# Staggered start offsets for the hi/lo weight rings and a padded row pitch for the split activation buffer

A Trainium2 kernel in raw Bass, reviewed for correctness before it was run.

## The reference

~~~python
import math
import jax, jax.numpy as jnp
from jax import lax
import numpy as np
D_MODEL = 2048
BATCH = 1
SEQ = 256
DEPTH = 1
CHUNK = 64
HEAD_DIM = 64
T5_HEADS = 16
A_HEADS = T5_HEADS
A_KV_HEADS = 2
A_WINDOW_CHUNKS = 2
A_WIDTH = A_HEADS * HEAD_DIM
B_HEADS = T5_HEADS
B_WIDTH = B_HEADS * HEAD_DIM
B_LATENT = 256
IDX_HEADS = 8
IDX_DIM = 64
TOPK_MAX = 256
B_QBLOCK = 128
C_HEADS = 16
C_WIDTH = C_HEADS * HEAD_DIM
C_PREV_CHUNKS = 8
C_REL_MAX = 256
C_REL_SIZE = CHUNK + C_REL_MAX
T5_PAST_BUCKETS = 24
T5_FUT_BUCKETS = 8
T5_BUCKETS = T5_PAST_BUCKETS + T5_FUT_BUCKETS
T5_PAST_EXACT = 12
T5_FUT_EXACT = 4
T5_MAX_DIST = 128
RMS_EPS = 1e-6
NEG = -1e30
PROJ_SIZES = (
    A_WIDTH, A_KV_HEADS * HEAD_DIM, A_KV_HEADS * HEAD_DIM, A_WIDTH,
    B_WIDTH, B_LATENT, IDX_HEADS * IDX_DIM, IDX_DIM, IDX_HEADS, B_WIDTH,
    C_WIDTH, C_WIDTH, C_WIDTH, C_WIDTH,
    D_MODEL, D_MODEL, D_MODEL,
)
PROJ_COLS = sum(PROJ_SIZES)
kernel_name = "hybrid_chunk_causal_swa_dsa_chunkattn"
def _rmsnorm(x, g):
    xf = x.astype(jnp.float32)
    y = xf * lax.rsqrt(jnp.mean(xf * xf, axis=-1, keepdims=True) + RMS_EPS)
    return (y * g.astype(jnp.float32)).astype(x.dtype)
def _split_cols(p):
    offs = np.cumsum(PROJ_SIZES)[:-1].tolist()
    return jnp.split(p, offs, axis=-1)
def _log_bucket(d, n, exact, max_dist):
    d = jnp.maximum(d, 0)
    df = jnp.maximum(d, 1).astype(jnp.float32)
    large = exact + (jnp.log(df / exact) / math.log(max_dist / exact) * (n - exact)).astype(jnp.int32)
    return jnp.where(d < exact, d, jnp.minimum(large, n - 1))
def _t5_bucket(rel):
    past = _log_bucket(-rel, T5_PAST_BUCKETS, T5_PAST_EXACT, T5_MAX_DIST)
    fut = T5_PAST_BUCKETS + _log_bucket(rel - 1, T5_FUT_BUCKETS, T5_FUT_EXACT, CHUNK)
    return jnp.where(rel > 0, fut, past)
def _band_chunks(t):
    parts = []
    for j in range(A_WINDOW_CHUNKS - 1, 0, -1):
        parts.append(jnp.pad(t[:, :-j], ((0, 0), (j, 0)) + ((0, 0),) * (t.ndim - 2)))
    parts.append(t)
    return jnp.concatenate(parts, axis=2)
def _mixer_a(q, k, v, sink, t5_bias):
    b, s = q.shape[:2]
    nc = s // CHUNK
    grp = A_HEADS // A_KV_HEADS
    w = A_WINDOW_CHUNKS * CHUNK
    q = q.reshape(b, nc, CHUNK, A_KV_HEADS, grp, HEAD_DIM)
    kb = _band_chunks(k.reshape(b, nc, CHUNK, A_KV_HEADS, HEAD_DIM))
    vb = _band_chunks(v.reshape(b, nc, CHUNK, A_KV_HEADS, HEAD_DIM))
    logits = jnp.einsum("bnqgrd,bnkgd->bngrqk", q, kb).astype(jnp.float32) * HEAD_DIM ** -0.5
    qi = jnp.arange(CHUNK, dtype=jnp.int32)
    key_off = jnp.arange(w, dtype=jnp.int32) - (A_WINDOW_CHUNKS - 1) * CHUNK
    rel = key_off[None, :] - qi[:, None]
    bias = t5_bias[:, _t5_bucket(rel)].astype(jnp.float32).reshape(A_KV_HEADS, grp, CHUNK, w)
    valid = (jnp.arange(nc, dtype=jnp.int32)[:, None] * CHUNK + key_off[None, :]) >= 0
    logits = jnp.where(valid[None, :, None, None, None, :], logits + bias, NEG)
    sink_l = sink.astype(jnp.float32).reshape(A_KV_HEADS, grp)[None, None, :, :, None, None]
    m = jnp.maximum(jnp.max(logits, axis=-1, keepdims=True), sink_l)
    p = jnp.exp(logits - m)
    probs = p / (jnp.sum(p, axis=-1, keepdims=True) + jnp.exp(sink_l - m))
    out = jnp.einsum("bngrqk,bnkgd->bnqgrd", probs.astype(vb.dtype), vb)
    return out.reshape(b, s, A_WIDTH)
def _mixer_b(q, ckv, iq, ik, iw, w_uk, w_uv, t5_bias):
    b, s = q.shape[:2]
    nb = s // B_QBLOCK
    k_sel = min(TOPK_MAX, s // 4)
    qs = q.reshape(b, nb, B_QBLOCK, B_HEADS, HEAD_DIM).swapaxes(0, 1)
    iqs = iq.reshape(b, nb, B_QBLOCK, IDX_HEADS, IDX_DIM).swapaxes(0, 1)
    iws = iw.reshape(b, nb, B_QBLOCK, IDX_HEADS).swapaxes(0, 1)
    tpos = jnp.arange(s, dtype=jnp.int32).reshape(nb, B_QBLOCK)
    key_chunk = jnp.arange(s, dtype=jnp.int32) // CHUNK
    def block(args):
        qb, iqb, iwb, tb = args
        rel_h = jax.nn.relu(jnp.einsum("bqhd,bsd->bqhs", iqb, ik).astype(jnp.float32) * IDX_DIM ** -0.5)
        score = jnp.einsum("bqh,bqhs->bqs", iwb.astype(jnp.float32), rel_h) * IDX_HEADS ** -0.5
        adm = key_chunk[None, :] <= (tb // CHUNK)[:, None]
        score = jnp.where(adm[None], score, NEG)
        _, idx = lax.top_k(score, k_sel)
        c_sel = jax.vmap(lambda c, i: c[i])(ckv, idx)
        q_lat = jnp.einsum("bqhd,hdc->bqhc", qb, w_uk)
        logits = jnp.einsum("bqhc,bqkc->bhqk", q_lat, c_sel).astype(jnp.float32) * HEAD_DIM ** -0.5
        rel = idx - tb[None, :, None]
        bias = jnp.moveaxis(jnp.take(t5_bias, _t5_bucket(rel), axis=1), 0, 1).astype(jnp.float32)
        valid = (idx // CHUNK) <= (tb // CHUNK)[None, :, None]
        logits = jnp.where(valid[:, None], logits + bias, NEG)
        p = jax.nn.softmax(logits, axis=-1).astype(c_sel.dtype)
        o_lat = jnp.einsum("bhqk,bqkc->bqhc", p, c_sel)
        return jnp.einsum("bqhc,hcd->bqhd", o_lat, w_uv)
    out = lax.map(block, (qs, iqs, iws, tpos))
    return out.swapaxes(0, 1).reshape(b, s, B_WIDTH)
def _mixer_c(q, k, v, rel_table):
    b, s = q.shape[:2]
    nc = s // CHUNK
    pad = C_PREV_CHUNKS * CHUNK
    band = pad + CHUNK
    q = q.reshape(b, s, C_HEADS, HEAD_DIM)
    k_pad = jnp.pad(k.reshape(b, s, C_HEADS, HEAD_DIM), ((0, 0), (pad, 0), (0, 0), (0, 0)))
    v_pad = jnp.pad(v.reshape(b, s, C_HEADS, HEAD_DIM), ((0, 0), (pad, 0), (0, 0), (0, 0)))
    qi = jnp.arange(CHUNK, dtype=jnp.int32)
    ki = jnp.arange(band, dtype=jnp.int32)
    dist = pad + qi[:, None] - ki[None, :]
    bias = rel_table[:, jnp.clip(dist, -(CHUNK - 1), C_REL_MAX) + CHUNK - 1].astype(jnp.float32)
    def chunk(n):
        qn = lax.dynamic_slice_in_dim(q, n * CHUNK, CHUNK, axis=1)
        kn = lax.dynamic_slice_in_dim(k_pad, n * CHUNK, band, axis=1)
        vn = lax.dynamic_slice_in_dim(v_pad, n * CHUNK, band, axis=1)
        logits = jnp.einsum("bqhd,bkhd->bhqk", qn, kn).astype(jnp.float32) * HEAD_DIM ** -0.5 + bias
        valid = n * CHUNK - pad + ki >= 0
        logits = jnp.where(valid, logits, NEG)
        p = jax.nn.softmax(logits, axis=-1).astype(vn.dtype)
        return jnp.einsum("bhqk,bkhd->bqhd", p, vn)
    out = lax.map(chunk, jnp.arange(nc, dtype=jnp.int32))
    return jnp.moveaxis(out, 0, 1).reshape(b, s, C_WIDTH)
def setup_inputs(seed: int = 0) -> dict:
    key = jax.random.key(seed)
    ks = jax.random.split(key, 14)
    f32 = jnp.float32
    nrm = lambda k, shape, scale: jax.random.normal(k, shape, f32) * scale
    return {
        "x": nrm(ks[0], (BATCH, SEQ, D_MODEL), 1.0),
        "ln_g": 1.0 + nrm(ks[1], (DEPTH, D_MODEL), 0.02),
        "w_in": nrm(ks[2], (DEPTH, D_MODEL, PROJ_COLS), D_MODEL ** -0.5),
        "ckv_g": 1.0 + nrm(ks[3], (DEPTH, B_LATENT), 0.02),
        "w_uk": nrm(ks[4], (DEPTH, B_HEADS, HEAD_DIM, B_LATENT), B_LATENT ** -0.5),
        "w_uv": nrm(ks[5], (DEPTH, B_HEADS, B_LATENT, HEAD_DIM), B_LATENT ** -0.5),
        "sink": nrm(ks[6], (DEPTH, A_HEADS), 0.5),
        "c_rel_bias": nrm(ks[7], (DEPTH, C_HEADS, C_REL_SIZE), 0.2),
        "t5_bias": nrm(ks[8], (T5_HEADS, T5_BUCKETS), 0.2),
        "w_pa": nrm(ks[9], (DEPTH, A_WIDTH, D_MODEL), A_WIDTH ** -0.5),
        "w_pb": nrm(ks[10], (DEPTH, B_WIDTH, D_MODEL), B_WIDTH ** -0.5),
        "w_pc": nrm(ks[11], (DEPTH, C_WIDTH, D_MODEL), C_WIDTH ** -0.5),
        "w_o": nrm(ks[12], (DEPTH, D_MODEL, D_MODEL), D_MODEL ** -0.5),
        "final_g": 1.0 + nrm(ks[13], (D_MODEL,), 0.02),
    }
def reference(x, ln_g, w_in, ckv_g, w_uk, w_uv, sink, c_rel_bias, t5_bias, w_pa, w_pb, w_pc, w_o, final_g):
    for l in range(DEPTH):
        h = _rmsnorm(x, ln_g[l])
        (qa, ka, va, za, qb, ckv, iq, ik, iw, zb, qc, kc, vc, zc, ga, gb, gc) = _split_cols(h @ w_in[l])
        ckv = _rmsnorm(ckv, ckv_g[l])
        ya = _mixer_a(qa, ka, va, sink[l], t5_bias) * jax.nn.silu(za)
        yb = _mixer_b(qb, ckv, iq, ik, iw, w_uk[l], w_uv[l], t5_bias) * jax.nn.silu(zb)
        yc = _mixer_c(qc, kc, vc, c_rel_bias[l]) * jax.nn.silu(zc)
        merged = (jax.nn.sigmoid(ga) * (ya @ w_pa[l])
                  + jax.nn.sigmoid(gb) * (yb @ w_pb[l])
                  + jax.nn.sigmoid(gc) * (yc @ w_pc[l]))
        x = x + merged @ w_o[l]
    return _rmsnorm(x, final_g)
_drawn_inputs = setup_inputs
def setup_inputs(seed=0):
    import zlib
    import numpy as np
    out = dict(_drawn_inputs(seed))
    spreads = {}
    factors = {'ln_g': 5.729,
     'ckv_g': 8.0,
     'sink': 8.0,
     'c_rel_bias': 6.318,
     't5_bias': 4.189,
     'final_g': 2.779}
    for name, (base, spread) in spreads.items():
        noise = np.random.default_rng([zlib.crc32(name.encode()), seed]).standard_normal(out[name].shape)
        drawn = base * np.exp(spread * noise) if base else spread * noise
        out[name] = __import__('jax').numpy.asarray(drawn.astype(out[name].dtype))
    for name, factor in factors.items():
        out[name] = (out[name] * factor).astype(out[name].dtype)
    return out
~~~

## The kernel before

This version passed the check below.

Parts that the change does not touch are left out, as marked.

~~~python
import math
from contextlib import ExitStack
import numpy as np
import concourse.bass as bass
from concourse import mybir
from concourse.alu_op_type import AluOpType as ALU
F32 = mybir.dt.float32
F32R = mybir.dt.float32r
ACT = mybir.ActivationFunctionType
P = 128
SEQ, D = 256, 2048
NT = SEQ // P
KT = D // P
HD = 64
BW = 1024
LAT = 256
IH = 8
CH = 512
EPS, NEG = 1e-6, -1e30
TAKEN = -3e38
SROW = 3 * P
NPAIR = 24
SIZES = dict(qa=1024, ka=128, va=128, za=1024, qb=1024, ckv=256, iq=512, ik=64, iw=8, zb=1024,
             qc=1024, kc=1024, vc=1024, zc=1024, ga=2048, gb=2048, gc=2048)
COL = dict(zip(SIZES, np.cumsum([0] + list(SIZES.values())[:-1]).tolist()))
NS = 4
# ... lines 27 to 34 left out
PRODUCTS = {"11 22": ((2, 0), (4, 1)), "21 12": ((5, 0),), "U1 U3": ((3, 0), (6, 1)), "U2 U4": ((0, 0), (1, 1)),
# ... lines 36 to 38 left out
CHUNKS = ([("kvc", 0, 0), ("v", 0, 0), ("v", 0, 1), ("iq", 0, 0), ("ka", 0, 0)] + quarters("q", 0)
# ... lines 40 to 43 left out
KINDS = [k for k, _, _ in CHUNKS]
PIECES = [{"uk": 1, "uv": 1, "kvc": 8, "iq": 8, "v": 8, "g": 8, "o": 8}.get(k, 4) if k != "G" else len(group_pieces(b, u)) for k, b, u in CHUNKS]
FIRST = np.cumsum([0] + PIECES).tolist()
NPIECE = FIRST[-1]
AT = {key: c for c, key in enumerate(CHUNKS)}
END = {key: FIRST[c + 1] for key, c in AT.items()}
PART = {FIRST[c] + j: (c, j, part, i) for c, k in enumerate(KINDS) if k == "G" for j, (part, i) in enumerate(group_pieces(*CHUNKS[c][1:]))}
USES = {c: [(j, n) for j, (part, _) in enumerate(group_pieces(*CHUNKS[c][1:])) for n, _ in PRODUCTS[part]]
        for c, k in enumerate(KINDS) if k == "G"}
LAST_SUM = {c: max(j for j, n in USES[c] if n == 0) for c in USES}
SUMS = [g for g in range(NPIECE) if g in PART and PART[g][2] == "U1 U3"]
LOADED = [g for g in range(NPIECE) if g not in PART or PART[g][2][0] != "U"]
RAW_OF = {g: d for d, g in enumerate(LOADED)}
P_MUL = {c: 2 * sum(KINDS[k] == "P" and CHUNKS[k][1] > 0 and KINDS[k + 1] != "G" for k in range(c))
         for c in range(len(CHUNKS))}
COPIED = ("kvc", "v", "uv")
SUMMED = ("q", "k", "uk", "ka")
KIND_OF = [k for k, n in zip(KINDS, PIECES) for _ in range(n)]
KW = 456
WIDTHS = dict(kvc=2 * KW, ka=512, uk=512)
BLOCKS = dict(iq=4, ka=1, q=2, k=2, uk=2, z=2)
LEAD = 2
IDX_AT = (3, 6)
IDX_PAIR = {4: 0, 5: 1, 7: 2, 8: 3}
RING = 4
RAWS = 6
YT_AT = (12, 6, 6)
WARM = 8
HELD = 6
def slots():
    for i in range(-1, 7):
        yield i, FIRST[AT["q", 1, 0]] + 2 + 5 * (i + 1)
    for i in range(7, 24):
        yield i, FIRST[AT["k", 0, 0]] + 6 + 7 * ((i - 7) // 2) + 5 * (i % 2 == 0)
SLOT_G = dict(slots())
SLOT_AT = {g: i for i, g in SLOT_G.items()}
def narrow_first():
    found = set()
    for g in range(1, NPIECE):
        if g not in FIRST and KIND_OF[g] in BLOCKS and (g - 1 not in found or g - 1 in SLOT_AT):
            found.add(g)
    return found
NARROW_FIRST = narrow_first()
def acts_before(c):
    return sum(k in COPIED for k in KINDS[:c])
def dves_before(c):
    return sum(k in COPIED + SUMMED + ("iq", "z", "P") for k in KINDS[:c])
def sums_before(c):
    return sum(BLOCKS.get(k, 0) for k in KINDS[:c])
def tanhs_before(c):
    return sum(4 if k == "G" else 2 * (k in "zg") for k in KINDS[:c])
def sums_of(c):
    return KINDS[:c].count("G")
def base(c):
    return 2 * ((c - sums_of(c)) % 2)
def tanhs_z(c):
    return 2 * sum(k == "z" for k in KINDS[:c])
def bucket(rel):
    f = np.float32
    def log_bucket(d, n, exact, most):
        if d < exact:
            return max(d, 0)
        x = np.log(f(d) / f(exact)) / f(math.log(most / exact)) * f(n - exact)
        return min(exact + int(x), n - 1)
    return 24 + log_bucket(rel - 1, 8, 4, 64) if rel > 0 else log_bucket(-rel, 24, 12, 128)
def hybrid_trunk(nc, x, x_t, w_s, bias, ckv_g, sink, final_g, out):
    x_v = x[0].rearrange("(t p) n -> p t n", p=P)
    out_v = out[0].rearrange("(t p) n -> p t n", p=P)
    with ExitStack() as ctx:
        def sb(name, shape, dt=F32):
            return ctx.enter_context(nc.sbuf_tensor(name, shape, dt))
        def sem(name):
            return ctx.enter_context(nc.semaphore(name))
        raw = sb("raw", [P, RAWS, 1024])
        w_hi = sb("w_hi", [P, RING, 1024], F32R)
        w_lo = sb("w_lo", [P, RING, 1024], F32R)
        hT = sb("hT", [P, KT, 2, SEQ], F32R)
        ybuf = sb("ybuf", [P, KT, SEQ], F32R)
        merged = sb("merged", [P, NT * D])
        big = sb("big", [P, 16 + 8 * BW])
        gate = sb("gate", [P, NT, CH])
        best8 = sb("best8", [P, NT, 8])
        ident = sb("ident", [P, P])
        ones = sb("ones", [P, P])
        rstd_row = sb("rstd_row", [P, SEQ])
        rstd_diag = sb("rstd_diag", [P, NT, P])
        ssq_x = sb("ssq_x", [P, NT, 2])
        ssq = sb("ssq", [P, NT])
        sinks = sb("sinks", [P, 48])
        neg_sinks = sb("neg_sinks", [P, 48])
        top = sb("top", [P, 4, NT])
        neg_top = sb("neg_top", [P, 4, NT])
        sink_arg = sb("sink_arg", [P, 4, NT])
        sink_exp = sb("sink_exp", [P, 4, NT])
        expsum = sb("expsum", [P, 4, NT])
        denom = sb("denom", [P, 4, NT])
        r_denom = sb("r_denom", [P, 4, NT])
        ssq_c = sb("ssq_c", [P, NT])
        ssq_o = sb("ssq_o", [P, NT, 5])
        ssq_f = sb("ssq_f", [P, NT])
        mean_f = sb("mean_f", [P, NT])
        mean_h = sb("mean_h", [P, NT])
        mean_sq = sb("mean_sq", [P, 3, NT])
        rstd = sb("rstd", [P, 3, NT])
        fence = sb("fence", [P, 3])
        spare = sb("spare", [P, 1])
        neg_half = sb("neg_half", [P, NT])
        with ExitStack() as attention:
            def early_sb(name, shape):
                return attention.enter_context(nc.sbuf_tensor(name, shape, F32))
            k_b = early_sb("k_b", [P, 8, SEQ])
            v_b = early_sb("v_b", [P, NT, BW])
            silu = early_sb("silu", [P, 2, SEQ])
            kT_a = early_sb("kT_a", [P, 2, SEQ])
            v_a = early_sb("v_a", [P, NT, 2 * HD])
            scores = early_sb("scores", [P, 4, SROW])
            probsT = early_sb("probsT", [P, 4, SROW])
            bias_t = early_sb("bias_t", [P, 2, 2, SROW])
            work = early_sb("work", [P, SROW])
            causal = early_sb("causal", [P, SROW])
            chosen = early_sb("chosen", [P, SROW])
        s_hi = sb("s_hi", [P, NS, 2, 2, P], F32R)
        s_lo = sb("s_lo", [P, NS, 2, 2, P], F32R)
        usum = sb("usum", [P, 2, 2, 1024])
        fin_g = sb("fin_g", [P, D])[:, :]
        h_hi, h_lo = hT[:, :, 0, :], hT[:, :, 1, :]
        y_hi, y_lo = ybuf[:, 0:8, :], ybuf[:, 8:16, :]
        u_hi = ybuf
        u_lo = h_lo
        ln_gT = big[:, 0:KT]
        blocks = big[:, 16:16 + 8 * BW]
        qT = [merged[:, 0:2 * BW].rearrange("p (m s) -> p m s", m=8),
              blocks[:, 0:2 * BW].rearrange("p (m s) -> p m s", m=8),
              blocks[:, 2 * BW:4 * BW].rearrange("p (m s) -> p m s", m=8)]
        kT_c = blocks[:, 4 * BW:6 * BW].rearrange("p (m s) -> p m s", m=8)
        v_c = blocks[:, 6 * BW:8 * BW].rearrange("p (t n) -> p t n", t=NT)
        x_res = blocks[:, 0:4 * BW].rearrange("p (t n) -> p t n", t=NT)
        out_rows = blocks[:, 4 * BW:8 * BW].rearrange("p (t n) -> p t n", t=NT)
        merged_v = merged[:, :].rearrange("p (t n) -> p t n", t=NT)
        ckvT = ybuf[:, 0:4, :].rearrange("p (c s) n -> p c s n", s=2)
        ckvT_hi, ckvT_lo = ckvT[:, :, 0, :], ckvT[:, :, 1, :]
        x_rows = merged[:, :].rearrange("p (t n) -> p t n", t=NT)
        early = k_b[:, :, :].rearrange("p m s -> p (m s)")
        ckv = early[:, 0:512].rearrange("p (t c) -> p t c", t=NT)
        ckvg = early[:, 512:768]
        ik = early[:, 768:1024].rearrange("p (t n) -> p t n", t=NT)
        ikT = early[:, 1536:1792]
        iw = early[:, 1792:1808].rearrange("p (t h) -> p t h", t=NT)
        iqT = v_b[:, 0, :].rearrange("p (b s) -> p b s", b=4)
        h_sum = blocks[:, 4 * BW:4 * BW + 512 * NS].rearrange("p (n k t s) -> p n k t s", n=NS, k=2, t=2)
# ... lines 194 to 196 left out
        bank = [ctx.enter_context(nc.psum_tensor(f"bank{n}", [P, CH], F32)) for n in range(8)]
# ... lines 198 to 207 left out
        stored = sem("stored")
        hi_half = sem("hi_half")
        lo_half = sem("lo_half")
        hi_ready = sem("hi_ready")
        lo_ready = sem("lo_ready")
        used = sem("used")
        act_evac = sem("act_evac")
# ... lines 215 to 268 left out
        norm_ready = sem("norm_ready")
        pT_ready = sem("pT_ready")
        pT0_copied = sem("pT0_copied")
        pT1_copied = sem("pT1_copied")
        pv_ready = sem("pv_ready")
        o_ready = sem("o_ready")
        y_ready = sem("y_ready")
        yT_hi = sem("yT_hi")
        yT_lo = sem("yT_lo")
        mT_ready = sem("mT_ready")
        mT_hi = sem("mT_hi")
        mT_lo = sem("mT_lo")
        sq_ready = sem("sq_ready")
        sum_ready = sem("sum_ready")
        gained = sem("gained")
        normed = sem("normed")
        by_act = sem("by_act")
        row0_done = sem("row0_done")
        part_sum = sem("part_sum")
        part_mean = sem("part_mean")
        def halves(g):
            if g >= NPIECE - 2:
                k = 8 * (g - NPIECE + 2)
                return [ybuf[:, n:n + 4, :].rearrange("p k s -> p (k s)") for n in (k, k + 4)]
            return [w[:, g % RING, 0:width(g)] for w in (w_hi, w_lo)]
        def source(g):
            if g in RAW_OF:
                return raw[:, RAW_OF[g] % RAWS, 0:width(g)]
            n = PART[g][2] == "U2 U4"
            return usum[:, SUMS.index(g - n) % 2, int(n), :]
        def wait_source(eng, g):
            if g in RAW_OF:
                eng.wait_ge(raw_in[RAW_OF[g] % RAWS], 16 * (RAW_OF[g] // RAWS + 1))
            else:
                if PART[g][2] == "U1 U3":
                    eng.wait_ge(u_first, SUMS.index(g) + 1)
                else:
                    eng.wait_ge(u_sum, 2 * SUMS.index(g - 1) + 2)
        def gate_of(c):
            n = CHUNKS[c][2]
            return gx.rearrange("p (t n) s -> p n t s", t=2)[:, n % 2, :, :]
        def wait(eng, s, value):
            if value > 0:
                eng.wait_ge(s, value)
        def width(g):
            if g in PART and PART[g][2] == "21 12":
                return CH
            return WIDTHS.get(KIND_OF[g], 1024)
        def k_rows(p):
# ... lines 318 to 336 left out
        def _(sp):
            def load(g):
                if g not in RAW_OF:
                    return
                d = RAW_OF[g]
                n = 1024 if g in PART else width(g)
                if d >= RAWS:
                    last = LOADED[d - RAWS]
                    sp.wait_ge(lo_ready, last + 1)
                    if last in PART and PART[last][2] in ("11 22", "21 12"):
                        sp.wait_ge(u_sum, 2 * sum(k <= last + 2 for k in SUMS))
                sp.dma_start(raw[:, d % RAWS, 0:n], w_s[d, :, 0:n]).then_inc(raw_in[d % RAWS], 16)
            def load_bias(p):
                wait(sp, biased, 4 * (p - 1))
# ... lines 351 to 355 left out
            for j in range(8):
# ... lines 357 to 359 left out
                if j < 2:
                    sp.dma_start(raw[:, j, 0:KW], w_s[j, :, 0:KW]).then_inc(raw_half[j], 16)
                    sp.dma_start(raw[:, j, KW:2 * KW], w_s[j, :, KW:2 * KW]).then_inc(raw_in[j], 16)
                else:
                    load(j)
# ... lines 365 to 386 left out
        def _(pool):
            def rms(n, src, width, count):
                pool.wait_ge(ssq_ready, count)
                nc.gpsimd.tensor_scalar(mean_sq[:, n, :], src, 1.0 / width, EPS, ALU.mult, ALU.add
                                        ).then_inc(mean_ready, 1)
                pool.wait_ge(mean_ready, n + 1)
# ... lines 393 to 419 left out
        def _(sc):
            def hi(g):
                if g >= NPIECE:
                    return
                wait_source(sc, g)
                wait(sc, used, END["P", 2, 3] if g >= NPIECE - 2 else g - RING + 1)
                nc.scalar.activation(halves(g)[0], source(g), ACT.Copy).then_inc(hi_ready, 1)
            def attend(g):
                if g - 1 in SLOT_AT:
                    q, odd = divmod(SLOT_AT[g - 1], 2)
                    if not odd:
                        for h in (1, 3):
                            sc.wait_ge(pT_ready, 4 * q + h + 1)
                            wait(sc, pv_ready, q)
                            nc.scalar.activation(probsT[:, h, :], bank[4 + h][:, 0:SROW], ACT.Copy
                                                 ).then_inc(pT1_copied, 1)
                    elif q >= 0:
                        sc.wait_ge(pv_ready, q + 1)
                        sc.wait_ge(scored, min(q + 2, NPAIR // 2))
                        for p in (2 * q, 2 * q + 1):
                            for t in range(NT):
                                nc.scalar.activation(qT[p // 8][:, p % 8, P * t:P * (t + 1)],
                                                     bank[4 + 2 * (p % 2) + t][:, SROW:CH], ACT.Copy, scale=0.25
                                                     ).then_inc(o_ready, 1)
                for e in range(2):
# ... lines 445 to 455 left out
            def uT_group(j):
                sc.wait_ge(xT_in[j], 16)
                for kt in (2 * j, 2 * j + 1):
                    nc.scalar.activation(u_hi[:, kt, :], x_cols(kt), ACT.Copy, scale=ln_gT[:, kt:kt + 1]
                                         ).then_inc(uT_hi, 1)
            def hT_group(k):
                for kt in range(4 * k, 4 * k + 4):
                    sc.wait_ge(x_scaled, kt + 1)
                    nc.scalar.activation(h_hi[:, kt, :], x_cols(kt), ACT.Copy).then_inc(hT_hi, 1)
            def scaled(dst, src):
                return nc.scalar.activation(dst, src, ACT.Copy, scale=rstd[:, 0, 0:1])
            def carry(c, n, scale=1.0):
                sc.wait_ge(used, FIRST[c + 1])
                nc.scalar.activation(gate[:, n % 2, SEQ:CH] if KINDS[c] != "iq" else gate[:, n // 2, SEQ * (n % 2):SEQ * (n % 2 + 1)],
                                     bank[base(c) + n][:, SEQ:CH], ACT.Copy, scale=scale).then_inc(carried, 1)
            def yT_split(b, k):
                sc.wait_ge(y_ready, 8 * b + 4 * k + 4)
                if b > 0:
                    sc.wait_ge(used, END["P", b - 1, 3])
                nc.scalar.activation(y_hi[:, 4 * k:4 * k + 4, :], qT[b][:, 4 * k:4 * k + 4, :], ACT.Copy
                                     ).then_inc(yT_hi, 1)
            def copy_chunk(c):
# ... lines 478 to 495 left out
            def sums_hi(k):
                n = slice(k * NS // 2, (k + 1) * NS // 2)
                sc.wait_ge(h_summed, 6)
                nc.scalar.activation(s_hi[:, n, :, :, :], h_sum[:, n, :, :, :], ACT.Copy).then_inc(s_hi_ready, 1)
            def copy_sums(c):
                sc.wait_ge(used, FIRST[c] + LAST_SUM[c] + 1)
                sc.wait_ge(dve_evac, dves_before(c))
                sc.wait_ge(s_lo_ready, 2)
                nc.scalar.copy(gx[:, 0, :], bank[2][:, :]).then_inc(g_copied, 1)
                nc.scalar.copy(gx[:, 1, :], bank[3][:, :]).then_inc(g_copied, 1)
            def tanh_sums(c):
                for a in range(4):
                    sc.wait_ge(g_final, 4 * sums_of(c) + a + 1)
                    nc.scalar.activation(gx[:, a, :], gx[:, a, :], ACT.Tanh, scale=0.5).then_inc(tanh_ready, 1)
            def transpose_hi(n):
                sc.wait_ge(mT_ready, n + 1)
                nc.scalar.activation(h_hi[:, 2 * n:2 * n + 2, :], two(bank[4 + n % 4][:, :]), ACT.Copy
                                     ).then_inc(mT_hi, 1)
            sc.dma_start(big[:, 0:16 + SEQ], x_t[:, 0:16 + SEQ]).then_inc(x0_in[0], 16)
            sc.dma_start(x_cols(1), x_t[:, 16 + SEQ:16 + 2 * SEQ]).then_inc(x0_in[1], 16)
            sc.wait_ge(zeroed, 1)
            nc.scalar.activation(spare[:, :], ones[:, 0:1], ACT.Copy).then_inc(table_in, 1)
            for g in range(2):
                if g == 1:
                    sc.wait_ge(x0_in[0], 16)
                    uT_group(1)
                sc.wait_ge(raw_half[g], 16)
                nc.scalar.activation(w_hi[:, g, 0:KW], raw[:, g, 0:KW], ACT.Copy).then_inc(hi_half, 1)
                sc.wait_ge(raw_in[g], 16)
                nc.scalar.activation(w_hi[:, g, KW:2 * KW], raw[:, g, KW:2 * KW], ACT.Copy).then_inc(hi_ready, 1)
            for c, (kind, b, u) in enumerate(CHUNKS):
                for j in range(PIECES[c]):
                    g = FIRST[c] + j
                    if kind == "kvc" and j + LEAD < 8:
                        uT_group(j + LEAD)
                    hi(g + LEAD)
                    attend(g)
                    if (kind, u) == ("v", 0) and 2 <= j < 6:
                        t, cols = j // 2 - 1, slice(D // 2 * (j % 2), D // 2 * (j % 2 + 1))
                        sc.wait_ge(x_in[t], 16)
                        nc.scalar.activation(x_rows[:, t, cols], x_rows[:, t, cols], ACT.Square,
                                             accum_out=ssq_x[:, t, j % 2:j % 2 + 1]).then_inc(sq_x, 1)
                    if (kind, u) == ("v", 0) and j == 7:
                        sc.wait_ge(used, END["kvc", 0, 0])
                        sc.wait_ge(rstd_ready, 1)
                        scaled(ik[:, 0, :].rearrange("p (r d) -> p r d", r=2),
                               bank[0][:, 0:HD].unsqueeze(1).to_broadcast([P, 2, HD]))
                        scaled(iw[:, 0, :], bank[0][:, HD:HD + IH])
                        scaled(v_a[:, 0, :], bank[0][:, 72:200])
                        scaled(ckv[:, 0, :], bank[0][:, 200:KW]).then_inc(act_evac, 1)
                    if (kind, u) == ("v", 1) and j == 0:
                        sc.wait_ge(row_ready, 1)
                        nc.scalar.copy(rstd_row[:, :], bank[7][:, 0:SEQ]).then_inc(row_copied, 1)
                    if (kind, u) == ("v", 1) and 2 <= j <= 5:
# ... lines 550 to 556 left out
                    if kind == "iq" and j == 3:
                        sc.wait_ge(ckvT_ready, 1)
                        sc.wait_ge(used, END["v", 0, 1])
                        nc.scalar.activation(ckvT_hi, two(bank[7][:, :]), ACT.Copy).then_inc(ckvT_hi_ready, 1)
                        sc.wait_ge(ikT_ready, 1)
                        nc.scalar.copy(ikT, bank[6][:, 0:SEQ]).then_inc(ikT_copied, 1)
# ... lines 563 to 597 left out
            for t in range(NT):
# ... lines 599 to 605 left out
                for cols in (slice(1280, 1536), slice(512, 1024)):
                    nc.scalar.activation(x_res[:, t, cols], x_res[:, t, cols], ACT.Copy, scale=rstd[:, 2, t:t + 1]
                                         ).then_inc(by_act, 1)
            sc.wait_ge(by_act, 4)
# ... lines 610 to 613 left out
        def _(ve):
            def lo(g):
                if g >= NPIECE:
                    return
                ve.wait_ge(hi_ready, g + 1)
                high, low = halves(g)
                nc.vector.tensor_tensor(low, source(g), high.bitcast(F32), ALU.subtract).then_inc(lo_ready, 1)
            def attend(g):
                if g - 1 in SLOT_AT:
# ... lines 623 to 672 left out
            def uT_group(j):
                for kt in (2 * j, 2 * j + 1):
                    ve.wait_ge(uT_hi, kt - 1)
                    nc.vector.scalar_tensor_tensor(
                        u_lo[:, kt, :], x_cols(kt), ln_gT[:, kt:kt + 1],
                        u_hi[:, kt, :].bitcast(F32), ALU.mult, ALU.subtract).then_inc(uT_lo, 1)
            def uT_first(e):
                ve.wait_ge(x0_in[e], 16)
                nc.vector.tensor_scalar(u_hi[:, e, :], x_cols(e), ln_gT[:, e:e + 1], None, ALU.mult).then_inc(uT_hi0, 1)
                ve.wait_ge(uT_hi0, e + 1)
                nc.vector.scalar_tensor_tensor(u_lo[:, e, :], x_cols(e), ln_gT[:, e:e + 1],
                                               u_hi[:, e, :].bitcast(F32), ALU.mult, ALU.subtract).then_inc(uT_lo, 1)
            def x_scale(k):
                for kt in range(4 * k, 4 * k + 4):
                    nc.vector.scalar_tensor_tensor(x_cols(kt), x_cols(kt), ln_gT[:, kt:kt + 1], rstd_row[:, :],
                                                   ALU.mult, ALU.mult).then_inc(x_scaled, 1)
            def hT_group(j):
                ve.wait_ge(used, FIRST[AT["v", 0, 1]] + j + 1)
                for kt in (2 * j, 2 * j + 1):
                    ve.wait_ge(hT_hi, kt + 1)
                    nc.vector.tensor_tensor(h_lo[:, kt, :], x_cols(kt), h_hi[:, kt, :].bitcast(F32), ALU.subtract
                                            ).then_inc(hT_lo, 1)
            def carried_part(c, n):
# ... lines 696 to 707 left out
            def yT_split(b, k):
                ve.wait_ge(yT_hi, 2 * b + k + 1)
                nc.vector.tensor_tensor(y_lo[:, 4 * k:4 * k + 4, :], qT[b][:, 4 * k:4 * k + 4, :],
                                        y_hi[:, 4 * k:4 * k + 4, :].bitcast(F32), ALU.subtract).then_inc(yT_lo, 1)
            def select_round(n):
                if n == 0:
# ... lines 714 to 779 left out
            def sum_13(g):
                other = raw[:, RAW_OF[g - 1] % RAWS, CH:2 * CH]
                wait_source(ve, g - 2)
                wait_source(ve, g - 1)
# ... lines 784 to 800 left out
            def h_combine(n):
                a11, a12, a21, a22 = (h_sum[:, :, k, t, :] for t in range(2) for k in range(2))
                ve.wait_ge(h_summed, n + 2)
                if n == 0:
                    ins = nc.vector.tensor_tensor(a22, a21, a22, ALU.subtract)
                elif n == 1:
                    ins = nc.vector.tensor_tensor(a21, a11, a21, ALU.subtract)
                elif n == 2:
                    ins = nc.vector.tensor_tensor(a11, a22, a11, ALU.subtract)
                else:
                    ins = nc.vector.tensor_tensor(a12, a12, a11, ALU.add)
                ins.then_inc(h_summed, 1)
            def sums_lo(k):
                n = slice(k * NS // 2, (k + 1) * NS // 2)
                ve.wait_ge(s_hi_ready, k + 1)
                nc.vector.tensor_tensor(s_lo[:, n, :, :, :], h_sum[:, n, :, :, :], s_hi[:, n, :, :, :].bitcast(F32),
                                        ALU.subtract).then_inc(s_lo_ready, 1)
            def combine(c, n):
                done = 4 * sums_of(c)
                if n == 0:
                    ve.wait_ge(g_copied, 2 * sums_of(c) + 2)
                    nc.vector.tensor_tensor(gx[:, 2, :], gx[:, 0, :], bank[0][:, :], ALU.add).then_inc(g_comb, 1)
                    ve.wait_ge(g_comb, done + 1)
                    nc.vector.tensor_tensor(gx[:, 1, :], gx[:, 1, :], gx[:, 2, :], ALU.subtract).then_inc(g_comb, 1)
                else:
                    ve.wait_ge(g_comb, done + 2)
                    nc.vector.tensor_tensor(gx[:, 3, :], gx[:, 1, :], bank[6][:, :], ALU.subtract).then_inc(g_comb, 1)
                    nc.vector.tensor_tensor(gx[:, 2, :], gx[:, 2, :], bank[6][:, :], ALU.add).then_inc(g_comb, 1)
            def finish_sums(c):
                ve.wait_ge(used, FIRST[c + 1])
                ve.wait_ge(g_comb, 4 * sums_of(c) + 4)
                for a, n in enumerate((5, 4, 1, 7)):
                    nc.vector.tensor_tensor(gx[:, a, :], gx[:, a, :], bank[n][:, :], ALU.add).then_inc(g_final, 1)
            def transpose_lo(n):
                ve.wait_ge(mT_hi, n + 1)
                nc.vector.tensor_tensor(h_lo[:, 2 * n:2 * n + 2, :], two(bank[4 + n % 4][:, :]),
                                        h_hi[:, 2 * n:2 * n + 2, :].bitcast(F32), ALU.subtract).then_inc(mT_lo, 1)
            def residual(u):
                c = AT["o", 0, u]
                ve.wait_ge(used, FIRST[c + 1])
                ve.wait_ge(res_in, 16)
                cols = slice(CH * u, CH * (u + 1))
                for t in range(NT):
                    nc.vector.tensor_tensor(out_rows[:, t, cols], bank[base(c) + t][:, :],
                                            x_res[:, t, cols], ALU.add).then_inc(sum_ready, 1)
                ve.wait_ge(fing_in, 16)
                for t in range(NT):
                    ve.wait_ge(sum_ready, NT * u + t + 1)
                    nc.vector.tensor_tensor(x_res[:, t, cols], out_rows[:, t, cols], fin_g[:, cols], ALU.mult
                                            ).then_inc(gained, 1)
            rounds = {("q", b, u): 4 * b + u - 4 for b in (1, 2) for u in range(4)}
            nc.vector.memset(h_hi[:, 0:2, :].bitcast(F32), 0.0).then_inc(warm_ready, 1)
            uT_first(0)
            for g in range(2):
                ve.wait_ge(hi_half, g + 1)
                nc.vector.tensor_tensor(w_lo[:, g, 0:KW], raw[:, g, 0:KW], w_hi[:, g, 0:KW].bitcast(F32),
                                        ALU.subtract).then_inc(lo_half, 1)
                if g == 0:
                    uT_first(1)
                ve.wait_ge(hi_ready, g + 1)
                nc.vector.tensor_tensor(w_lo[:, g, KW:2 * KW], raw[:, g, KW:2 * KW],
                                        w_hi[:, g, KW:2 * KW].bitcast(F32), ALU.subtract).then_inc(lo_ready, 1)
                if g == 0:
                    uT_group(1)
            for c, (kind, b, u) in enumerate(CHUNKS):
                for j in range(PIECES[c]):
                    g = FIRST[c] + j
                    if kind == "kvc" and j + LEAD < 8:
                        uT_group(j + LEAD)
                    normalise(g, 1)
                    lo(g + LEAD)
                    attend(g)
                    normalise(g, 0)
                    if (kind, u) == ("v", 0) and j == 6:
                        ve.wait_ge(sq_x, 4)
                        nc.vector.tensor_reduce(ssq[:, :], ssq_x[:, :, :], axis=mybir.AxisListType.X, op=ALU.add
                                                ).then_inc(ssq_ready, 1)
                    if (kind, u) == ("v", 0) and j == 7:
                        ve.wait_ge(rstd_ready, 1)
                        ve.wait_ge(ident_ready, 1)
                        for t in range(NT):
                            nc.vector.tensor_scalar(rstd_diag[:, t, :], ident[:, :], rstd[:, 0, t:t + 1], None, ALU.mult
                                                    ).then_inc(diag_ready, 1)
                    if (kind, u) == ("v", 0) and j == 7:
                        ve.wait_ge(used, END["kvc", 0, 0])
                        ve.wait_ge(rstd_ready, 1)
# ... lines 887 to 891 left out
                        nc.vector.tensor_scalar(v_a[:, 1, :], bank[1][:, 72:200], r, None, ALU.mult)
                        nc.vector.tensor_scalar(ckv[:, 1, :], bank[1][:, 200:KW], r, None, ALU.mult
                                                ).then_inc(dve_evac, 1)
                        ve.wait_ge(sink_in, 16)
# ... lines 896 to 898 left out
                    if (kind, u) == ("v", 1) and j == 0:
                        ve.wait_ge(row_copied, 1)
                        ve.wait_ge(uT_lo, KT)
                        ve.wait_ge(uT_hi, KT - 2)
                    if (kind, u) == ("v", 1) and j < 4:
                        x_scale(j)
# ... lines 905 to 914 left out
                    if kind == "iq" and j == 3:
                        ve.wait_ge(ckvT_hi_ready, 1)
                        nc.vector.tensor_tensor(ckvT_lo, two(bank[7][:, :]), ckvT_hi.bitcast(F32), ALU.subtract
                                                ).then_inc(ckvT_lo_ready, 1)
                    if kind == "q" and b == 0:
# ... lines 920 to 1025 left out
        def _(pe):
# ... lines 1027 to 1045 left out
            def parts(g, n):
                return [w.rearrange("p (k n) -> p k n", n=n) for w in halves(g)]
            def rows_step(g, c, e, kt, n_kt, hi_t, lo_t, ts=range(NT)):
                cols = KW if KINDS[c] == "kvc" else CH
                wh, wl = parts(g, cols)
                for t in ts:
# ... lines 1052 to 1057 left out
            def first_step(g, e, x_part, w_part):
                kt = 2 * g + e
                w = parts(g, KW)[w_part][:, e, :]
                for t in range(NT):
                    ins = mm(bank[t][:, 0:KW], x_part[:, kt, t * P:(t + 1) * P], w,
                             start=kt == 0 and w_part == 0 and x_part is u_hi, stop=kt == KT - 1 and w_part == 1)
                return ins
            def wide_run(g, c, j, n_kt, hl_t, last):
# ... lines 1066 to 1080 left out
            def cols_product(c, j, hl_t):
# ... lines 1082 to 1084 left out
                if g in NARROW_FIRST:
                    pe.wait_ge(lo_ready, g + 1)
                    narrow_run(g, c, j, n_kt, hl_t, False)
                    ins = wide_run(g, c, j, n_kt, hl_t, last)
                else:
                    pe.wait_ge(hi_ready, g + 1)
                    wide_run(g, c, j, n_kt, hl_t, False)
                    pe.wait_ge(lo_ready, g + 1)
                    ins = narrow_run(g, c, j, n_kt, hl_t, last)
                ins.then_inc(used, 1)
            def product(c, j, hi_t, lo_t):
                g = FIRST[c] + j
                pe.wait_ge(lo_ready, g + 1)
                for e in range(2):
                    ins = rows_step(g, c, e, 2 * j + e, 2 * PIECES[c], hi_t, lo_t)
# ... lines 1100 to 1109 left out
            def group_step(g):
# ... lines 1111 to 1119 left out
                else:
                    k = int(part == "p 21 12")
                    left = block_of(i, k, 0), block_of(i, 1 - k, 0), block_of(i, 1 - k, 1), block_of(i, k, 1)
                pe.wait_ge(lo_ready, g + 1)
                if part == "11 22":
                    pe.wait_ge(s_lo_ready, 2)
                for (n, half), x in zip(PRODUCTS[part], left):
                    uses = [x for x, m in USES[c] if m == n]
                    if n < 2 and j == uses[0]:
                        if KINDS[c - 1] == "z":
                            pe.wait_ge(z_sum, tanhs_z(c))
                        else:
                            pe.wait_ge(dve_evac, dves_before(c))
                    ins = block_product(n, x, halves(g), half, j == uses[0], j == uses[-1])
                ins.then_inc(used, 1)
            def attend(i):
# ... lines 1136 to 1195 left out
            for g in range(2):
                for e, high, low in ((0, hi_half, lo_half), (1, hi_ready, lo_ready)):
                    pe.wait_ge(high, g + 1)
                    if g == 0:
# ... lines 1200 to 1207 left out
                ins.then_inc(used, 1)
            for c, (kind, b, u) in enumerate(CHUNKS):
                banks_free(c)
                for j in range(PIECES[c]):
                    g = FIRST[c] + j
                    if g >= NPIECE - HELD:
                        pe.wait_ge(lo_ready, g + 1)
                        for e in range(2):
                            ins = rows_step(g, c, e, 2 * j + e, KT, h_hi, h_lo, (0,))
                        if g == NPIECE - 1:
                            ins.then_inc(row0_done, 1)
                    elif kind == "kvc":
                        if j > 1:
                            pe.wait_ge(hi_ready, g + 1)
                            pe.wait_ge(uT_lo, 2 * (j + 1))
                            for e in range(2):
                                first_step(g, e, u_hi, 0)
                                first_step(g, e, u_lo, 0)
                            pe.wait_ge(lo_ready, g + 1)
                            for e in range(2):
                                ins = first_step(g, e, u_hi, 1)
# ... lines 1229 to 1238 left out
                    elif kind == "iq":
                        pe.wait_ge(hT_lo, 2 * j + 2)
                        cols_product(c, j, hT)
                        if j == 2:
                            pe.wait_ge(ckv_normed, 2)
# ... lines 1244 to 1267 left out
                    elif kind in ("q", "k", "z", "ka"):
                        cols_product(c, j, hT)
                    elif kind == "G":
                        group_step(g)
# ... lines 1272 to 1298 left out
            for g in range(NPIECE - HELD, NPIECE):
                for e in range(2):
                    ins = rows_step(g, AT["o", 0, 3], e, 2 * (g - FIRST[AT["o", 0, 3]]) + e, KT, h_hi, h_lo, (1,))
                ins.then_inc(used, 1)
_INS = ["x", "x_t", "w_s", "bias", "ckv_g", "sink", "final_g"]
# ... lines 1304 to 1348 left out
def kernel(**inputs):
# ... lines 1350 to 1356 left out
    for name in _INS:
        a = _np.ascontiguousarray(laid[name])
        arrays[f"in_{name}_dram"] = a
        args.append(nc.dram_tensor(f"in_{name}_dram", a.shape, _mybir.dt.from_np(a.dtype), kind="ExternalInput").ap())
    args.append(nc.dram_tensor("out_dram", (1, SEQ, D), _mybir.dt.float32, kind="ExternalOutput").ap())
# ... lines 1362 to 1365 left out
~~~

## The change

The change moves the four ring slots of `w_hi` and `w_lo`, and the rows of `hT`, so that they start at different multiples of a 16-byte SBUF line instead of at equal power-of-two pitches. `LINE`, `HI_AT` and `LO_AT` give each slot its start, and both buffers grow by the largest offset. `halves(g)` becomes the only place that turns a piece number into addresses, and the two start-up pieces now go through it as well. `hT` becomes a view over a padded tensor, so the arithmetic and the synchronisation stay as they were.

~~~diff
--- before.py
+++ after.py
@@ -69,8 +69,11 @@
 RAWS = 6
 YT_AT = (12, 6, 6)
 WARM = 8
 HELD = 6
+LINE = 4
+HI_AT = [1024 * i + LINE * n for i, n in enumerate((0, 1, 4, 16))]
+LO_AT = [1024 * i + LINE * n for i, n in enumerate((2, 8, 3, 24))]
 def slots():
     for i in range(-1, 7):
         yield i, FIRST[AT["q", 1, 0]] + 2 + 5 * (i + 1)
     for i in range(7, 24):
@@ -114,11 +117,11 @@
             return ctx.enter_context(nc.sbuf_tensor(name, shape, dt))
         def sem(name):
             return ctx.enter_context(nc.semaphore(name))
         raw = sb("raw", [P, RAWS, 1024])
-        w_hi = sb("w_hi", [P, RING, 1024], F32R)
-        w_lo = sb("w_lo", [P, RING, 1024], F32R)
-        hT = sb("hT", [P, KT, 2, SEQ], F32R)
+        w_hi = sb("w_hi", [P, RING * 1024 + LINE * 16], F32R)
+        w_lo = sb("w_lo", [P, RING * 1024 + LINE * 24], F32R)
+        hT_t = sb("hT", [P, KT, 2 * SEQ + LINE], F32R)
         ybuf = sb("ybuf", [P, KT, SEQ], F32R)
         merged = sb("merged", [P, NT * D])
         big = sb("big", [P, 16 + 8 * BW])
         gate = sb("gate", [P, NT, CH])
@@ -165,8 +168,9 @@
         s_hi = sb("s_hi", [P, NS, 2, 2, P], F32R)
         s_lo = sb("s_lo", [P, NS, 2, 2, P], F32R)
         usum = sb("usum", [P, 2, 2, 1024])
         fin_g = sb("fin_g", [P, D])[:, :]
+        hT = hT_t[:, :, 0:2 * SEQ].rearrange("p k (a s) -> p k a s", a=2)
         h_hi, h_lo = hT[:, :, 0, :], hT[:, :, 1, :]
         y_hi, y_lo = ybuf[:, 0:8, :], ybuf[:, 8:16, :]
         u_hi = ybuf
         u_lo = h_lo
@@ -289,9 +293,9 @@
         def halves(g):
             if g >= NPIECE - 2:
                 k = 8 * (g - NPIECE + 2)
                 return [ybuf[:, n:n + 4, :].rearrange("p k s -> p (k s)") for n in (k, k + 4)]
-            return [w[:, g % RING, 0:width(g)] for w in (w_hi, w_lo)]
+            return [w[:, at[g % RING]:at[g % RING] + width(g)] for w, at in ((w_hi, HI_AT), (w_lo, LO_AT))]
         def source(g):
             if g in RAW_OF:
                 return raw[:, RAW_OF[g] % RAWS, 0:width(g)]
             n = PART[g][2] == "U2 U4"
@@ -519,11 +523,11 @@
                 if g == 1:
                     sc.wait_ge(x0_in[0], 16)
                     uT_group(1)
                 sc.wait_ge(raw_half[g], 16)
-                nc.scalar.activation(w_hi[:, g, 0:KW], raw[:, g, 0:KW], ACT.Copy).then_inc(hi_half, 1)
+                nc.scalar.activation(halves(g)[0][:, 0:KW], raw[:, g, 0:KW], ACT.Copy).then_inc(hi_half, 1)
                 sc.wait_ge(raw_in[g], 16)
-                nc.scalar.activation(w_hi[:, g, KW:2 * KW], raw[:, g, KW:2 * KW], ACT.Copy).then_inc(hi_ready, 1)
+                nc.scalar.activation(halves(g)[0][:, KW:2 * KW], raw[:, g, KW:2 * KW], ACT.Copy).then_inc(hi_ready, 1)
             for c, (kind, b, u) in enumerate(CHUNKS):
                 for j in range(PIECES[c]):
                     g = FIRST[c] + j
                     if kind == "kvc" and j + LEAD < 8:
@@ -852,15 +856,15 @@
             nc.vector.memset(h_hi[:, 0:2, :].bitcast(F32), 0.0).then_inc(warm_ready, 1)
             uT_first(0)
             for g in range(2):
                 ve.wait_ge(hi_half, g + 1)
-                nc.vector.tensor_tensor(w_lo[:, g, 0:KW], raw[:, g, 0:KW], w_hi[:, g, 0:KW].bitcast(F32),
+                nc.vector.tensor_tensor(halves(g)[1][:, 0:KW], raw[:, g, 0:KW], halves(g)[0][:, 0:KW].bitcast(F32),
                                         ALU.subtract).then_inc(lo_half, 1)
                 if g == 0:
                     uT_first(1)
                 ve.wait_ge(hi_ready, g + 1)
-                nc.vector.tensor_tensor(w_lo[:, g, KW:2 * KW], raw[:, g, KW:2 * KW],
-                                        w_hi[:, g, KW:2 * KW].bitcast(F32), ALU.subtract).then_inc(lo_ready, 1)
+                nc.vector.tensor_tensor(halves(g)[1][:, KW:2 * KW], raw[:, g, KW:2 * KW],
+                                        halves(g)[0][:, KW:2 * KW].bitcast(F32), ALU.subtract).then_inc(lo_ready, 1)
                 if g == 0:
                     uT_group(1)
             for c, (kind, b, u) in enumerate(CHUNKS):
                 for j in range(PIECES[c]):
~~~

## The check

The check is the build for the chip, then a run in the instruction-level simulator with its race detector on. The run must end, and the outputs must be finite and agree with the reference within bounds. The ways it can end:

A. it passes
B. a data race: two accesses to the same memory (SBUF, PSUM or DRAM) that nothing orders, a PSUM bank conflict among them
C. a semaphore race: a wait that different increments can meet, or an increment or clear that is not ordered with a wait and can change what the wait sees
D. deadlock or hang: instructions wait on each other for ever, whether the build finds the cycle, the simulator stops, or the run times out
E. NaN or inf turns up in an output or on the way
F. wrong values: finite, but they differ from the reference by more than the check allows
G. a read of memory that was never written or still holds another tile's data, or an access out of bounds
H. the build refuses the kernel: no space, an operand or instruction that the hardware rules do not allow, or a check of the builder such as low-precision accumulation
I. the chip stops the program with an error

## The review, before the run

**Ring slots, w_hi.** `HI_AT` evaluates to 0, 1028, 2064, 3136. With the full width of 1024 the slots cover 0–1024, 1028–2052, 2064–3088 and 3136–4160. They are disjoint, and the last end equals the allocation `RING * 1024 + LINE * 16` = 4160. Safe.

**Ring slots, w_lo.** This is the place that deserves the least trust. The multipliers are `(2, 8, 3, 24)`, which are not increasing. `LO_AT` evaluates to 8, 1056, 2060, 3168.
- Slot 0 covers 8–1032.
- Slot 1 covers 1056–2080.
- Slot 2 covers 2060–3084.
- Slot 3 covers 3168–4192, and the allocation is 4192.

Slot 1 ends at 2080 and slot 2 starts at 2060. The last 20 columns of slot 1 are therefore the first 20 columns of slot 2. Nothing goes out of bounds, so no size check can notice it.

**Does a piece reach the overlap?** The first chunk is `kvc`, 8 pieces of width 2 * 456 = 912. Piece 1 or 5 in slot 1 ends at 1968, so the start-up code is clear. Pieces 8–15 are the first `v` chunk, which is not in `WIDTHS` and so has width 1024. Piece 9 is in slot 1 and covers 1056–2080. Piece 10 is in slot 2 and starts at 2060.

**What orders the two?** The vector engine writes piece 10's low half in `lo(g + LEAD)` at g = 8. `lo(10)` waits only for `hi_ready` 11. `hi(10)` waits on `used` for `g - RING + 1` = 7, so only pieces 0–6 need to be consumed. That rule protects the slot's previous tenant, piece 6, and says nothing about piece 9.

TensorE reads piece 9's low half after `lo_ready` reaches 10, and `used` reaches 10 only when it is done. No shown wait of the vector engine before `lo(10)` asks for `used` 10. TensorE's wait for `lo_ready` 10 does not cover the eleventh increment either. The write of columns 2060–2080 and the matmul read of the same bytes are unordered. With a two-piece lead, the write will often land before the read.

The same pair recurs for most later full-width pieces with g % 4 == 1, because each is followed two pieces ahead of use by slot 2.

**Values.** The clobbered words are low-order residuals replaced by other residuals, finite and small. They would be wrong, but the error might stay within tolerance. The race detector should report the conflict before any output is compared.

**hT.** The row pitch becomes 516, and `hT_t[:, :, 0:2 * SEQ]` splits into two contiguous halves of 256. `h_hi`, `h_lo`, `u_lo` and the moving operand in `cols_product(c, j, hT)` keep their shapes. The 4 pad columns are never read through the view. Safe.

**Start-up pieces.** `halves(g)[0][:, 0:KW]` and `[:, KW:2 * KW]` match what `parts(g, KW)` reads. For g = 0 and 1, `halves` takes the ring branch with width 912. Semaphores are unchanged. Safe.

**Last two pieces.** They still use `ybuf`, untouched.

**Space.** The growth is 64 + 96 + 64 fp32 words, or 896 bytes per partition. Adding up the visible tensors, with the attention set as the larger overlay, gives about 52,300 words, or 204–205 KiB. The Trainium skill's SBUF page puts the usable size at about 208 KiB. It fits.

**Alignment.** All offsets are multiples of 16 bytes, legal for fp32-sized elements. Dtypes are unchanged.

**Semaphore counts and deadlock.** No wait or increment was added, removed or moved, so C and D gain nothing.

Chances: A 2%, B 91%, C 0.5%, D 0.5%, E 0.5%, F 3.5%, G 0.5%, H 1%, I 0.5%.

Forecast: B

## The result

The version failed with a data race.

~~~text
RaceCondition: Single-core race (core 0)
WRITE(w_lo) without proper synchronization with prior op READ(w_lo) which is PE instruction #90, but this WRITE is only synchronized with PE instructions through #80.
Prior Instruction I-5209 :  PE Matmult out=[dt.float32@bank1_set:[[512, 128], [1, 456]]] in=[dt.float32r@w_lo_set+2060:[[4192, 128], [1, 456]], dt.float32r@ybuf_set+3200:[[4096, 128], [1, 128]]] start_tensor_calc=False stop_tensor_calc=False tile_size=(128, 128) tile_position=(0, 0) 
Current Instruction I-2881 : DVE TensorTensor wait:S[hi_ready]>=10 out=[dt.float32r@w_lo_set+1056:[[4192, 128], [1, 1024]]] in=[dt.float32@raw_set+3072:[[6144, 128], [1, 1024]], dt.float32@w_hi_set+1028:[[4160, 128], [1, 1024]]] op=AluOpType.subtract  update:S[lo_ready]++1
~~~

## The repair

A later version passed the same check. Against the failing version:

~~~diff
--- before.py
+++ after.py
@@ -66,19 +66,19 @@
 IDX_AT = (3, 6)
 IDX_PAIR = {4: 0, 5: 1, 7: 2, 8: 3}
 RING = 4
 RAWS = 6
 YT_AT = (12, 6, 6)
 WARM = 8
 HELD = 6
 LINE = 4
 HI_AT = [1024 * i + LINE * n for i, n in enumerate((0, 1, 4, 16))]
-LO_AT = [1024 * i + LINE * n for i, n in enumerate((2, 8, 3, 24))]
+LO_AT = [1024 * i + LINE * n for i, n in enumerate((2, 3, 8, 24))]
 def slots():
     for i in range(-1, 7):
         yield i, FIRST[AT["q", 1, 0]] + 2 + 5 * (i + 1)
     for i in range(7, 24):
         yield i, FIRST[AT["k", 0, 0]] + 6 + 7 * ((i - 7) // 2) + 5 * (i % 2 == 0)
 SLOT_G = dict(slots())
 SLOT_AT = {g: i for i, g in SLOT_G.items()}
 def narrow_first():
     found = set()
~~~

## Why

The fault is the line `LO_AT = [1024 * i + LINE * n for i, n in enumerate((2, 8, 3, 24))]`. It gives starts 8, 1056, 2060 and 3168. A full-width piece takes 1024 words, so slot 1 covers 1056–2080 while slot 2 begins at 2060. The two slots share words 2060–2080, inside the allocation of 4192. `HI_AT` has increasing multipliers, and its slots are disjoint.

The synchronisation still assumes that a slot shares memory with no other slot. For a ring piece, `hi(g)` waits for `used` at `g - RING + 1`, which covers pieces up to the same slot's previous tenant and none after it. `lo(g)` waits for `hi_ready` at `g + 1` and inherits that ordering.

The message can be matched to pieces:

- **The write.** It waits for `hi_ready` 10, so it is `lo(9)`, issued in the vector engine's trip g = 7. Its other operands agree: `w_hi` at 1028 is slot 1, and `raw` at 3072 is 9 % 6 = 3. Piece 9 belongs to the first `v` chunk, and its printed width of 1024 covers 1056–2080.
- **The read.** It starts at 2060, which is slot 2, and is 456 wide. The `ybuf` operand starts at 3200 = 12 * 256 + 128, so it is kt = 12, t = 1. In `first_step`, `kt = 2 * g + e` gives g = 6, e = 0. This is piece 6's low half.

`hi(9)` waits for `used` 6, which means that pieces 0 to 5 are consumed. Piece 6 needs `used` 7. The write is therefore unordered with TensorE's read of words 2060–2516, and they collide on 2060–2080. The message's "only synchronized with PE instructions through #80", against #90, fits this: the wait reaches the end of piece 5, and the read lies in piece 6.

Earlier trips cannot collide this way. Pieces 0 to 7 are 912 words wide, so slot 1's tenants 1 and 5 end at 1968. Piece 9 is the first full-width tenant of slot 1.

A mirrored collision follows from the same overlap. `lo(10)` writes slot 2 from 2060 while piece 9's low half may still be needed, because `hi(10)` asks `used` for no more than 7. The run stopped before reporting that pair.

The repair swaps two multipliers: `(2, 3, 8, 24)` gives starts 8, 1036, 2080 and 3168. The slots become 8–1032, 1036–2060, 2080–3104 and 3168–4192. They are disjoint and the allocation is unchanged. This is the only line the repair changes, and it cures the fault: with disjoint slots the existing per-slot wait again covers every earlier reader of the slot's words. The padded `hT`, the `halves` rewrite and the start-up pieces stayed as they were in the version that passed, so the fault is not in them.

The message names the read as the prior op. Not settled: which access would come first on a chip, and how large the error would have been had the run continued. Adding waits so that `lo(9)` follows `used` 7 and `lo(10)` follows `used` 10 would order these two pairs, at the cost of the lead; not run.

## On a chip

It could do harm on a chip: the slots really share 20 words per partition, and if VectorE's write of piece 9 lands first, TensorE reads piece 9's low residuals in place of the first 20 columns of piece 6's low half. This rests on the code's arithmetic and on the Trainium skill's "The Big Picture", which says that engines run in parallel and that unsynchronised access to the same memory is a real hazard. Whether the timing would make it happen, and whether the error would exceed the bounds, is not shown.

## The review in hindsight

The review was right. The deciding step was computing all four `LO_AT` ranges after seeing that the multipliers do not increase: "Slot 1 ends at 2080 and slot 2 starts at 2060." It then checked which widths reach the overlap and found that the `hi(g)` wait protects the slot's own previous tenant and not piece 9.

One real flaw is that it followed the overlap in one direction only. It named `lo(10)` writing slot 2 over piece 9's tail. The checker reported an earlier pair: `lo(9)`, in slot 1, writing over the head of piece 6, still held in slot 2. The review did state that piece 6 is slot 2's previous tenant, but it used this only for piece 10. Applying the same formula to g = 9 gives 9 - 4 + 1 = 6, so piece 6 is not covered; that was visible in the lines shown.

## What to carry to other kernels

When ring slots get individual offsets instead of a uniform pitch, write out start and end of each slot at the widest piece and check that each end is at most the next start; a total that fits the allocation shows nothing about overlap between slots. A wait for a slot's own previous tenant does not by itself cover a later tenant of a neighbouring slot whose words overlap it. If two slots do overlap, test both directions: each slot's write against the neighbour's current tenant and against the tenant left from the previous round.
